# Extra filler matmuls on TensorE through the sparse-attention phase, written into spare PSUM columns of projection slots

A Trainium2 kernel in raw Bass, reviewed for correctness before it was run.

## The reference

~~~python
import math
import jax, jax.numpy as jnp
from jax import lax
import numpy as np
D_MODEL = 1024
BATCH = 1
SEQ = 512
DEPTH = 2
DEC_BATCH = 1
DEC_SEQ = 32
PAST_LEN = 256
CHUNK = 64
HEAD_DIM = 64
N_HEADS_A = 8
N_HEADS_B = 8
WIDTH_A = N_HEADS_A * HEAD_DIM
WIDTH_B = N_HEADS_B * HEAD_DIM
MIX_WIDTH = WIDTH_A + WIDTH_B
IDX_HEADS = 8
IDX_DIM = 64
TOPK_MAX = 256
Q_BLOCK = 128
N_BUCKETS = 32
T5_MAX_DISTANCE = 128
D_FF = 2816
CONV_WIDTH = 3
EPS = 1e-6
PROJ_SPLITS = (WIDTH_A, WIDTH_A, WIDTH_A, WIDTH_B, WIDTH_B, WIDTH_B, IDX_HEADS * IDX_DIM, IDX_DIM, IDX_HEADS)
PROJ_WIDTH = 3 * WIDTH_A + 3 * WIDTH_B + IDX_HEADS * IDX_DIM + IDX_DIM + IDX_HEADS
kernel_name = "hybrid_stickbreaking_dsa_convffn_step"
def rms_norm(x, g):
    xf = x.astype(jnp.float32)
    y = xf * lax.rsqrt(jnp.mean(xf * xf, axis=-1, keepdims=True) + EPS)
    return (y * g.astype(jnp.float32)).astype(x.dtype)
def split_cols(a, sizes):
    out, start = [], 0
    for s in sizes:
        out.append(a[..., start:start + s])
        start += s
    return out
def to_blocks(a, bs):
    B, T = a.shape[:2]
    return a.reshape((B, T // bs, bs) + a.shape[2:]).swapaxes(0, 1)
def from_blocks(a):
    a = a.swapaxes(0, 1)
    return a.reshape((a.shape[0], a.shape[1] * a.shape[2]) + a.shape[3:])
def t5_bucket(rel):
    half = N_BUCKETS // 2
    max_exact = half // 2
    base = jnp.where(rel > 0, half, 0)
    n = jnp.abs(rel)
    large = max_exact + (jnp.log(jnp.maximum(n, 1).astype(jnp.float32) / max_exact)
                         / math.log(T5_MAX_DISTANCE / max_exact) * (half - max_exact)).astype(jnp.int32)
    large = jnp.minimum(large, half - 1)
    return base + jnp.where(n < max_exact, n, large)
def stick_breaking(q, k, v, q_pos, k_pos):
    B, T, H, dh = q.shape
    bs = min(Q_BLOCK, T)
    scale = dh ** -0.5
    def block(args):
        qb, pb = args
        z = jnp.einsum('bqhd,bkhd->bhqk', qb, k).astype(jnp.float32) * scale
        causal = (k_pos[None, :] < pb[:, None])[None, None]
        log_beta = jax.nn.log_sigmoid(z)
        log_1mb = jnp.where(causal, jax.nn.log_sigmoid(-z), 0.0)
        between = lax.cumsum(log_1mb, axis=3, reverse=True) - log_1mb
        w = jnp.where(causal, jnp.exp(log_beta + between), 0.0)
        return jnp.einsum('bhqk,bkhd->bqhd', w.astype(v.dtype), v)
    out = lax.map(block, (to_blocks(q, bs), q_pos.reshape(T // bs, bs)))
    return from_blocks(out)
def indexed_sparse_attention(q, k, v, qi, ki, wi, q_pos, k_pos, rel_bias, top_k):
    B, T, H, dh = q.shape
    L = k.shape[1]
    bs = min(Q_BLOCK, T)
    kf = k.reshape(B, L, H * dh)
    vf = v.reshape(B, L, H * dh)
    gather = jax.vmap(lambda a, i: a[i])
    def block(args):
        qb, qib, wib, pb = args
        s = jax.nn.relu(jnp.einsum('bqhd,bkd->bqhk', qib, ki).astype(jnp.float32) * IDX_DIM ** -0.5)
        score = jnp.einsum('bqhk,bqh->bqk', s, wib.astype(jnp.float32) * IDX_HEADS ** -0.5)
        admissible = (k_pos[None, :] // CHUNK) <= (pb[:, None] // CHUNK)
        score = jnp.where(admissible[None], score, -jnp.inf)
        _, idx = lax.top_k(score, top_k)
        sel_pos = k_pos[idx]
        valid = (sel_pos // CHUNK) <= (pb[None, :, None] // CHUNK)
        ks = gather(kf, idx).reshape(B, bs, top_k, H, dh)
        vs = gather(vf, idx).reshape(B, bs, top_k, H, dh)
        logits = jnp.einsum('bqhd,bqkhd->bqhk', qb, ks).astype(jnp.float32) * dh ** -0.5
        bias = rel_bias[t5_bucket(sel_pos - pb[None, :, None])].astype(jnp.float32)
        logits = logits + jnp.swapaxes(bias, 2, 3)
        logits = jnp.where(valid[:, :, None, :], logits, -jnp.inf)
        p = jax.nn.softmax(logits, axis=-1)
        return jnp.einsum('bqhk,bqkhd->bqhd', p.astype(vs.dtype), vs)
    out = lax.map(block, (to_blocks(q, bs), to_blocks(qi, bs), to_blocks(wi, bs), q_pos.reshape(T // bs, bs)))
    return from_blocks(out)
def conv_ffn(h, conv_state, w_up, conv_w, conv_b, w_down):
    T = h.shape[1]
    u = h @ w_up
    ext = jnp.concatenate([conv_state, u], axis=1)
    c = conv_b
    for i in range(CONV_WIDTH):
        c = c + ext[:, i:i + T] * conv_w[i]
    a, g = jnp.split(c, 2, axis=-1)
    y = (jax.nn.silu(g) * a) @ w_down
    return y, ext[:, ext.shape[1] - (CONV_WIDTH - 1):]
def trunk_layer(x, q_pos, caches, top_k, rel_bias, norm1, w_in, q_norm, k_norm, w_out, norm2, w_up, conv_w, conv_b, w_down):
    B, T, _ = x.shape
    h = rms_norm(x, norm1)
    a_q, a_k, a_v, b_q, b_k, b_v, i_q, i_k, i_w = split_cols(h @ w_in, PROJ_SPLITS)
    a_q = a_q.reshape(B, T, N_HEADS_A, HEAD_DIM)
    a_k = a_k.reshape(B, T, N_HEADS_A, HEAD_DIM)
    a_v = a_v.reshape(B, T, N_HEADS_A, HEAD_DIM)
    b_q = rms_norm(b_q.reshape(B, T, N_HEADS_B, HEAD_DIM), q_norm)
    b_k = rms_norm(b_k.reshape(B, T, N_HEADS_B, HEAD_DIM), k_norm)
    b_v = b_v.reshape(B, T, N_HEADS_B, HEAD_DIM)
    i_q = i_q.reshape(B, T, IDX_HEADS, IDX_DIM)
    new_rows = (a_k, a_v, b_k, b_v, i_k)
    if caches is None:
        ka, va, kb, vb, ki = new_rows
        conv_state = jnp.zeros((B, CONV_WIDTH - 1, 2 * D_FF), x.dtype)
    else:
        ka, va, kb, vb, ki = [jnp.concatenate([c, r], axis=1) for c, r in zip(caches[:5], new_rows)]
        conv_state = caches[5]
    k_pos = jnp.arange(ka.shape[1], dtype=jnp.int32)
    o_a = stick_breaking(a_q, ka, va, q_pos, k_pos)
    o_b = indexed_sparse_attention(b_q, kb, vb, i_q, ki, i_w, q_pos, k_pos, rel_bias, top_k)
    x = x + jnp.concatenate([o_a.reshape(B, T, WIDTH_A), o_b.reshape(B, T, WIDTH_B)], axis=-1) @ w_out
    f, conv_new = conv_ffn(rms_norm(x, norm2), conv_state, w_up, conv_w, conv_b, w_down)
    return x + f, new_rows + (conv_new,)
def setup_inputs(seed: int = 0) -> dict:
    key = jax.random.key(seed)
    ks = jax.random.split(key, 20)
    f32 = jnp.float32
    nrm = lambda k, shape, s=1.0: jax.random.normal(k, shape, f32) * s
    return {
        "x_prompt": nrm(ks[0], (BATCH, SEQ, D_MODEL)),
        "x_sample": nrm(ks[1], (DEC_BATCH, DEC_SEQ, D_MODEL)),
        "cache_a_k": nrm(ks[2], (DEPTH, DEC_BATCH, PAST_LEN, N_HEADS_A, HEAD_DIM)),
        "cache_a_v": nrm(ks[3], (DEPTH, DEC_BATCH, PAST_LEN, N_HEADS_A, HEAD_DIM)),
        "cache_b_k": nrm(ks[4], (DEPTH, DEC_BATCH, PAST_LEN, N_HEADS_B, HEAD_DIM)),
        "cache_b_v": nrm(ks[5], (DEPTH, DEC_BATCH, PAST_LEN, N_HEADS_B, HEAD_DIM)),
        "cache_idx_k": nrm(ks[6], (DEPTH, DEC_BATCH, PAST_LEN, IDX_DIM)),
        "state_ffn_conv": nrm(ks[7], (DEPTH, DEC_BATCH, CONV_WIDTH - 1, 2 * D_FF)),
        "rel_bias": nrm(ks[8], (N_BUCKETS, N_HEADS_B), 0.5),
        "norm1": 1.0 + nrm(ks[9], (DEPTH, D_MODEL), 0.01),
        "w_in": nrm(ks[10], (DEPTH, D_MODEL, PROJ_WIDTH), D_MODEL ** -0.5),
        "q_norm": 1.0 + nrm(ks[11], (DEPTH, HEAD_DIM), 0.01),
        "k_norm": 1.0 + nrm(ks[12], (DEPTH, HEAD_DIM), 0.01),
        "w_out": nrm(ks[13], (DEPTH, MIX_WIDTH, D_MODEL), MIX_WIDTH ** -0.5),
        "norm2": 1.0 + nrm(ks[14], (DEPTH, D_MODEL), 0.01),
        "w_up": nrm(ks[15], (DEPTH, D_MODEL, 2 * D_FF), D_MODEL ** -0.5),
        "conv_w": nrm(ks[16], (DEPTH, CONV_WIDTH, 2 * D_FF), CONV_WIDTH ** -0.5),
        "conv_b": nrm(ks[17], (DEPTH, 2 * D_FF), 0.01),
        "w_down": nrm(ks[18], (DEPTH, D_FF, D_MODEL), D_FF ** -0.5),
    }
def reference(x_prompt, x_sample, cache_a_k, cache_a_v, cache_b_k, cache_b_v, cache_idx_k, state_ffn_conv,
              rel_bias, norm1, w_in, q_norm, k_norm, w_out, norm2, w_up, conv_w, conv_b, w_down):
    t_p = x_prompt.shape[1]
    t_s = x_sample.shape[1]
    past = cache_a_k.shape[2]
    pos_p = jnp.arange(t_p, dtype=jnp.int32)
    pos_s = past + jnp.arange(t_s, dtype=jnp.int32)
    topk_p = min(TOPK_MAX, t_p // 4)
    topk_s = min(TOPK_MAX, (past + t_s) // 4)
    yp, ys = x_prompt, x_sample
    p_states, s_states = [], []
    for l in range(DEPTH):
        lw = (rel_bias, norm1[l], w_in[l], q_norm[l], k_norm[l], w_out[l], norm2[l], w_up[l], conv_w[l], conv_b[l], w_down[l])
        yp, st_p = trunk_layer(yp, pos_p, None, topk_p, *lw)
        caches = (cache_a_k[l], cache_a_v[l], cache_b_k[l], cache_b_v[l], cache_idx_k[l], state_ffn_conv[l])
        ys, st_s = trunk_layer(ys, pos_s, caches, topk_s, *lw)
        p_states.append(st_p)
        s_states.append(st_s)
    stk = lambda sts, i: jnp.stack([s[i] for s in sts], axis=0)
    p_a_k, p_a_v, p_b_k, p_b_v, p_idx_k, p_conv = [stk(p_states, i) for i in range(6)]
    s_a_k, s_a_v, s_b_k, s_b_v, s_idx_k, s_conv = [stk(s_states, i) for i in range(6)]
    return (yp, ys, p_a_k, p_a_v, p_b_k, p_b_v, p_idx_k, p_conv, s_a_k, s_a_v, s_b_k, s_b_v, s_idx_k, s_conv)
_drawn_inputs = setup_inputs
def setup_inputs(seed=0):
    import zlib
    import numpy as np
    out = dict(_drawn_inputs(seed))
    spreads = {}
    factors = {'q_norm': 8.0, 'k_norm': 6.074, 'norm2': 3.924, 'conv_b': 4.445}
    for name, (base, spread) in spreads.items():
        noise = np.random.default_rng([zlib.crc32(name.encode()), seed]).standard_normal(out[name].shape)
        drawn = base * np.exp(spread * noise) if base else spread * noise
        out[name] = __import__('jax').numpy.asarray(drawn.astype(out[name].dtype))
    for name, factor in factors.items():
        out[name] = (out[name] * factor).astype(out[name].dtype)
    return out
~~~

## The kernel before

This version passed the check below.

Parts that the change does not touch are left out, as marked.

~~~python
from contextlib import ExitStack
import math
import numpy as np
import concourse.bass as bass
from concourse import mybir
F32 = mybir.dt.float32
F32R = mybir.dt.float32r
BF16 = mybir.dt.bfloat16
ALU = mybir.AluOpType
ACT = mybir.ActivationFunctionType
P = 128
DM, SEQ, DEPTH, DEC, PAST = 1024, 512, 2, 32, 256
CHUNK, HD, NH, IDX_HEADS = 64, 64, 8, 8
DFF = 2816
EPS = 1e-6
N_BUCKETS, T5_MAX = 32, 128
TOK = SEQ + DEC
HALF = TOK // 2
KT = DM // P
PAIRS = NH // 2
QB = SEQ // P
KS = PAST + DEC
SKB = 3
TOPK_P = min(256, SEQ // 4)
TOPK_S = min(256, (PAST + DEC) // 4)
FT = DFF // P
PARTS = [8, 8, FT - 16]
UFT = 2 * FT
BIG = float(2.0 ** 100)
OUTSIDE = -3.0e38
TAKEN = -3.35e38
TAKEN_MAX = -3.2e38
EARLY = 3
AHEAD = KT - 2
X_CHUNKS = 4
LINE = 640
REL0 = 511
ZCAP = 40.0
COLS = [SEQ - c * P for c in range(QB)]
WOFF = [sum((b + 1) * P for b in range(c)) for c in range(QB + 1)]
def t5_bucket_of(rel):
    half, exact = N_BUCKETS // 2, N_BUCKETS // 4
    base = half if rel > 0 else 0
    n = abs(rel)
    if n < exact:
        return base + n
    large = exact + int(np.float32(np.log(np.float32(n / exact)) / np.float32(math.log(T5_MAX / exact)))
                        * np.float32(half - exact))
    return base + min(large, half - 1)
def constants():
    k, q = np.arange(P)[:, None], np.arange(P)[None, :]
    ident = (k == q)
    f = np.stack([ident, np.ones((P, P)), (k // HD == q // HD), (k + q == P - 1)]).astype(np.float32)
    neg = np.stack([-(k >= q).astype(np.float32), -np.ones((P, P))]).astype(np.float32)
    rep = (k % DEC == q % DEC) & (k < DEC)
    b = np.stack([ident, np.where(k >= q, -BIG, 0.0), rep]).astype(np.float32)
    hot = np.zeros((N_BUCKETS, LINE), np.float32)
    for r in range(LINE):
        hot[t5_bucket_of(r - REL0), r] = 1.0
    return f, neg, b, hot
class Events:
    def __init__(self, sem, keys, by=1):
        by_layer = keys if isinstance(keys, dict) else {l: keys for l in range(DEPTH)}
        self.sem = sem
        self.nth = {}
        for l in range(DEPTH):
            for k in by_layer[l]:
                assert (l, k) not in self.nth
                self.nth[(l, k)] = (len(self.nth) + 1) * by
        self.total = len(self.nth) * by
    def at(self, layer, key):
        return self.nth[(layer, key)]
    def last(self, layer, key):
        return self.nth[(layer - 1, key)]
def product(kind, i):
    return [("G", kind, i, 0), ("G", kind, i, 1)]
B_TILES = [(2 * p + e, b) for p in range(PAIRS) for b in range(QB) for e in range(2)] + [("s", 0), ("s", 1)]
def a_phase():
    fill = [("aq", 1), ("ak", 1), ("aq", 2), ("ak", 2), ("aq", 3), ("ak", 3), ("bv", 0), ("bv", 1), ("bv", 2)]
    halves = [half for u in fill for half in product(*u)]
    turn, leave = [("T", "av", PAIRS - 1), ("T", "ak", 0)], []
    def take():
        half = halves.pop(0)
        if half[3] == 1:
            leave.append(("E", *half[1:3]))
        return [half]
    def left():
        unit = leave.pop(0)
        if unit[1] in ("ak", "bv"):
            turn.append(("T", *unit[1:]))
        return [unit]
    def turned():
        return [turn.pop(0)] if turn else []
    s = []
    for h in range(NH - 2):
        s += [("AZ", h), ("AP", h)] + ([("AW", h // 2 - 1)] if h % 2 == 0 and h else []) + take() + take() + left() + [("TOPK", 1 + h % 2), ("AS", h)]
        s += (turned() if h % 2 == 0 else []) + [("AX", h)] + (turned() if h % 2 == 0 else [])
        s += take() + (left() if h % 2 else [])
        if h == NH - 3:
            s += turned()
    assert not halves and not leave
    bq, bk, bq1 = product("bq", 0), product("bk", 0), product("bq", 1)
    s += [("AZ", 6), ("AP", 6), ("AW", 2)] + turn + [bq[0], bq[1], ("E", "bq", 0), ("S", "bq", 0), ("AS", 6), ("AX", 6)]
    s += [("N", "bq", 0), ("Y", "bq", 0), bk[0], ("M", "bq", 0), ("W", "bq", 0), ("AZ", 7), ("AP", 7), bk[1], bq1[0]]
    s += [("E", "bk", 0), ("S", "bk", 0), ("TOPK", 1), ("AS", 7), ("AX", 7), ("N", "bk", 0), ("Y", "bk", 0), ("TOPK", 1)]
    s += [("ASZ",), ("AW", 3), bq1[1], ("ASP",), ("E", "bq", 1), ("ASS",), ("M", "bk", 0), ("W", "bk", 0), ("S", "bq", 1), product("bk", 1)[0], ("ASV",)]
    return s
def b_phase():
    n = len(B_TILES) // 2
    first, half, after = ({j: [] for j in range(n + 1)} for _ in range(3))
    for q in range(PAIRS - 1):
        p, j = q + 1, QB * q
        k = product("bk", p)
        first[j] += [("N", "bq", p), ("BR", j), ("Y", "bq", p), ("M", "bq", p)]
        half[j] += [k[0]] if q else []
        after[j] += [("W", "bq", p)]
        first[j + 1] += [("BR", j + 1)]
        half[j + 1] += [k[1], ("E", "bk", p)]
        after[j + 1] += [("S", "bk", p)]
        first[j + 2] += [("N", "bk", p), ("BR", j + 2), ("Y", "bk", p), ("M", "bk", p)]
        first[j + 3] += [("T", "bk", p - 1), ("BR", j + 3), ("W", "bk", p)]
        if p < PAIRS - 1:
            later = product("bq", p + 1)
            half[j + 2] += [later[0]]
            half[j + 3] += [later[1], ("E", "bq", p + 1)]
            after[j + 3] += [("S", "bq", p + 1)]
    last = QB * (PAIRS - 1)
    value = product("bv", PAIRS - 1)
    half[last - 1] += [value[0]]
    half[last] += [value[1], ("E", "bv", PAIRS - 1)]
    first[last] += [("T", "bk", PAIRS - 1)]
    first[last + 1] += [("T", "bv", PAIRS - 1)]
    half[last + 1] += [("G", "wo", 0, 0)]
    half[last + 3] += [("G", "wo", 1, 0)]
    for j in range(last, n):
        first[j] += [("BR", j)]
    for j in range(9):
        after[j] += [("TOPK", 1)]
    for j in range(KT // 2):
        after[9 + j // 2] += [("O", j)]
    s = []
    for j in range(n + 1):
        if j < n:
            s += [("BL", j), ("BX", 2 * j), ("BX", 2 * j + 1)]
        s += first[j] + half[j]
        if j >= 2 and B_TILES[2 * j - 4][1] == QB - 1:
            s += [("BV", (j - 2) // QB)]
        if j:
            s += [("BT", 2 * j - 2), ("BT", 2 * j - 1)]
        s += after[j]
    s += [("BV", "s")]
    return s
def layer_steps(l):
    halves = product("ik", 0)
    norm = [("R", 1), ("Y", "R", 1), ("M", "R", 1), ("E", "ik", 0)]
    s = [("LK", "i"), halves[0], halves[1], ("LG",)]
    s += product("iq", 0) + norm if l == 0 else norm + product("iq", 0)
    s += [("E", "iq", 0)] + product("iq", 1) + [("E", "iq", 1), ("kci",), ("LK", "a"), ("T", "ik", 0), ("IDX", 0, 0)]
    for p, unit in enumerate((("iq", 2), ("iq", 3), ("av", 0))):
        halves = product(*unit)
        s += [halves[0], ("IDX", p, 1), halves[1], ("E", *unit), ("IDX", p + 1, 0)]
    halves = product("av", 1)
    s += [("kc", "a"), ("LK", "b"), halves[0], ("IDX", PAIRS - 1, 1), halves[1]]
    flips = [[("flip", i) for i in range(a, b)] if l == 0 else [] for a, b in ((0, 4), (4, 8), (8, 10))]
    s += [("T", "av", 0), ("E", "av", 1), ("TOPK", 1)] + flips[0]
    s += product("av", 2) + [("T", "av", 1), ("E", "av", 2), ("kc", "b"), ("LK", "p"), ("TOPK", 1)] + flips[1]
    s += product("aq", 0) + flips[2] + [("T", "av", 2), ("E", "aq", 0), ("TOPK", 1)] + product("ak", 0) + [("E", "ak", 0), ("TOPK", 1)]
    s += product("av", 3) + [("E", "av", 3), ("par",), ("TOPK", 1)]
    s += a_phase()
    s += b_phase()
    s += [("O", j) for j in range(KT // 2, KT)]
    s += [("G", "wo", 0, 1), ("E", "wo", 0), ("X", 2, 0), ("G", "wo", 1, 1), ("E", "wo", 1), ("X", 2, 1)]
    for m in range(2, KT):
        s += product("wo", m) + [("E", "wo", m), ("X", 2, m)]
    f = 0
    for part, n in enumerate(PARTS):
        for j in range(n):
            if f + j == 0:
                s += product("ua", 0) + [("R", 2), ("Y", "R", 2), ("M", "R", 2), ("E", "ua", 0)]
            elif j:
                s += product("ua", f + j) + [("E", "ua", f + j)]
            s += product("ug", f + j) + [("E", "ug", f + j)]
            if j < n - 1:
                s += [("F", f + j)]
        f += n
        last = part == len(PARTS) - 1
        if not last:
            s += product("ua", f) + [("F", f - 1), ("E", "ua", f)]
        else:
            s += [("F", f - 1)]
        down = [product("wd", part * KT + m) for m in range(KT)]
        if last:
            down[0:2] = [[down[0][0], down[1][0], down[0][1]], [down[1][1]]]
        for m in range(KT):
            s += down[m]
            if last and l == DEPTH - 1 and m:
# ... lines 197 to 225 left out
def ring_before(i, n, slots, total=None):
    if i >= slots:
        return True, i - slots
    return False, max(j for j in range(n) if j % slots == i % slots)
def trunk(nc, io, out):
    units, steps = schedule()
    NU = len(units)
    unit_no = {u: n for n, u in enumerate(units)}
    RAW, SPLIT = 2, 2
# ... lines 235 to 257 left out
    with ctx:
        def sb(name, shape, dt=F32):
            return ctx.enter_context(nc.sbuf_tensor(name, shape, dt))
        def sem(name):
            return ctx.enter_context(nc.semaphore(name))
        x_t = sb("x_t", [P, KT, TOK])
        h_hi = sb("h_hi", [P, KT, TOK], F32R)
        h_lo = sb("h_lo", [P, KT, TOK], F32R)
        with ExitStack() as early:
            def eb(name, shape, dt=F32):
                return early.enter_context(nc.sbuf_tensor(name, shape, dt))
# ... lines 269 to 271 left out
        with ExitStack() as pro:
            x_nat = pro.enter_context(nc.sbuf_tensor("x_nat", [P, QB, DM], F32))
            xs_nat = pro.enter_context(nc.sbuf_tensor("xs_nat", [DEC, DM], F32))
# ... lines 275 to 294 left out
        ident, ones, head_ones, anti = (cf[:, i, :] for i in range(4))
        neg_tri_r, neg_ones_r = cr[:, 0, :], cr[:, 1, :]
        neg_tri, neg_ones = neg_tri_r.bitcast(F32), neg_ones_r.bitcast(F32)
        ident_b, causal_b, rep_b = (cb[:, i, :] for i in range(3))
        with ExitStack() as same:
            work = same.enter_context(nc.sbuf_tensor("work", [P, WOFF[QB]], F32))
# ... lines 301 to 322 left out
        U = TOK + 4
# ... lines 324 to 328 left out
        g_ps = [ctx.enter_context(nc.psum_tensor(f"g_ps{i}", [P, 2, 512], F32)) for i in range(2)]
        a_pair = [ctx.enter_context(nc.psum_tensor(f"a_ps{i}", [P, 2, 512], F32)) for i in range(2)]
        a_ps = [a_pair[i // 2][:, i % 2, :] for i in range(4)]
        slots = g_ps + a_pair
        def gslot(l, key):
            return slots[slot_of[(l, key)]]
        line_dram = nc.dram_tensor("bias_line", (NH, LINE), F32, kind="Internal").ap()
# ... lines 336 to 350 left out
        x_split = ev("x_split", x_keys)
        x_new = ev("x_new", [("wo", m) for m in range(KT)] + [("wd", m) for m in range(3 * KT)])
        xg_done = ev("xg_done", x_keys)
        norms = [("R", 1)] + [(k, 0) for k in ("bq", "bk")] + [(k, p) for p in range(1, PAIRS) for k in ("bq", "bk")] + [("R", 2)]
        sq_done = ev("sq_done", of_layers(lambda st: st[0] == "S"))
        sqx_done = ev("sqx_done", [("R", 1), ("R", 2)])
# ... lines 357 to 361 left out
        t_done = ev("t_done", of_layers(lambda st: st[0] == "T"))
        rows_out = ev("rows_out", [("ik",)] + [(n, p) for n in ("ak", "bk") for p in range(PAIRS)], 32)
        v_out = ev("v_out", ["a", "b"], 48)
        ikdup = ev("ikdup", ["i"], 32)
        kc_done = ev("kc_done", ["i", "a", "b"])
        IB = QB + 1
# ... lines 368 to 421 left out
        def gview(l, key, parts=P):
            return gslot(l, key)[0:parts, :, 0:HALF]
        def halves(ap):
            return ap.rearrange("p (a b) -> p a b", a=2)
# ... lines 426 to 432 left out
        def unit_source(l, n):
            kind, i = units[n]
            if kind in ("wo",):
                src = io["w_out"][l][:, i * P:(i + 1) * P]
            elif kind == "ua":
# ... lines 438 to 444 left out
            else:
                W = NH * HD
                at = {"aq": 0, "ak": W, "av": 2 * W, "bq": 3 * W, "bk": 4 * W, "bv": 5 * W, "iq": 6 * W, "ik": 7 * W}[kind]
                w = HD + IDX_HEADS if kind == "ik" else P
                src = io["w_in"][l][:, at + i * P:at + i * P + w]
            return src.rearrange("(k p) c -> p k c", p=P)
        q_use = [("iq", p) for p in range(PAIRS)] + [("aq", p) for p in range(PAIRS)] + [("bq", p) for p in range(PAIRS)]
        k_use = [("ik", 0)] + [("ak", p) for p in range(PAIRS)] + [("bk", p) for p in range(PAIRS)]
        def q_slot(kind, p):
            return q_use.index((kind, p)) % 2
        def k_slot(kind, p):
            return k_use.index((kind, p)) % 2
        def rows_source(kind, p):
            if kind in ("av", "bv"):
                return (nraw, vb)[p % 2][:]
            return k_t[:, k_slot(kind, p), :]
# ... lines 461 to 466 left out
        ZB = [(0, 512), (512, 512), (1024, 256)]
        SPLIT_W = [512, COLS[1], 256]
# ... lines 469 to 495 left out
        def x_high(act, which, j):
            act.activation(prob_f(j), x_t[:, j, :], ACT.Copy, scale=gains[:, which - 1, j:j + 1])
            act.drain()
            act.activation(h_hi[:, j, :], prob_f(j), ACT.Copy).then_inc(xg_done.sem, 1)
        def squares(dve, j):
            part, total = sq[:, 0, :], sq[:, 1, :]
# ... lines 502 to 510 left out
        def x_low(pool, j):
            pool.tensor_tensor(h_lo[:, j, :], prob_f(j), h_hi[:, j, :].bitcast(F32), ALU.subtract).then_inc(x_split.sem, 1)
        def freed(eng, l, key):
            eng.sem_inc(g_free[slot_of[(l, key)]].sem, 1)
# ... lines 515 to 612 left out
        def _(sp):
# ... lines 614 to 624 left out
            for l, st in steps:
# ... lines 626 to 649 left out
                elif k == "LG":
                    sp.wait_ge(xg_done.sem, xg_done.at(l, ("X", 1, KT - 1)))
                    if l:
                        sp.wait_ge(r_done.sem, r_done.last(l, ("bk", PAIRS - 1)))
                    sp.dma_start(gains[:], io["gains"][l]).then_inc(gains_in.sem, 16)
                    sp.dma_start(qk_gain[:], io["qk_gain"][l]).then_inc(gains_in.sem, 16)
# ... lines 656 to 704 left out
        def _(act):
# ... lines 706 to 711 left out
            for l, st in steps:
# ... lines 713 to 721 left out
                elif k == "X":
# ... lines 723 to 731 left out
                    else:
                        act.wait_ge(gains_in.sem, gains_in.at(l, "g"))
                        act.wait_ge(x_new.sem, x_new.at(l, ("wo", j)))
                        act.wait_ge(g_full.sem, g_full.at(l, ("G", "bk", PAIRS - 1)))
                    if i >= 2:
                        act.wait_ge(x_split.sem, x_split.at(*x_order[i - 2]))
# ... lines 738 to 746 left out
                elif k == "Y":
                    act.wait_ge(v_done.sem, v_done.at(l, st[1:]))
                    if st[1:] == ("bq", 0):
                        act.wait_ge(g_full.sem, g_full.at(l, ("T", "bv", 1)))
                    act.activation(vb[:], va[:], ACT.Ln)
                    act.drain()
                    act.activation(vb[:], vb[:], ACT.Exp, scale=-0.5).then_inc(y_done.sem, 1)
                elif k == "T":
                    kind, p = st[1], st[2]
                    act.wait_ge(g_full.sem, g_full.at(l, st))
                    g = gslot(l, st)
                    if kind in ("av", "bv"):
                        cols = slice(p * P, (p + 1) * P)
                        if p == 0 and kind == "av":
                            if l:
                                act.wait_ge(g_full.sem, g_full.last(l, ("G", "wd", 3 * KT - 1)))
                            if l:
                                act.wait_ge(v_out.sem, v_out.last(l, "b"))
                        if kind == "bv":
                            act.wait_ge(o_full.sem, o_full.at(l, ("a", p)))
                            act.wait_ge(v_out.sem, v_out.at(l, "a"))
# ... lines 768 to 881 left out
                elif k == "F":
# ... lines 883 to 892 left out
                    if j == 0:
                        if part:
                            act.wait_ge(g_full.sem, g_full.at(l, ("G", "wd", part * KT - 1)))
                        else:
                            act.wait_ge(g_full.sem, g_full.at(l, ("G", "wo", KT - 1)))
                    for lo, src in ((0, cbuf["ua"][:, 0:SEQ]), (SEQ, cbuf["ua"][:, SEQ + 2:U - 2])):
                        ins = act.activation(act_hi[:, j, lo:lo + (SEQ if lo == 0 else DEC)], src, ACT.Copy)
                    ins.then_inc(a_hi.sem, 1)
                elif k == "tail":
                    act.wait_ge(g_full.sem, g_full.at(l, st))
                    act.wait_ge(rows_out.sem, rows_out.at(l, row_keys[-1]))
                    g = gslot(l, st)
                    ins = act.activation(tail_nat[:], g[0:UFT, 0, :].rearrange("p (a c) -> p a c", a=4), ACT.Copy)
                    act.drain()
# ... lines 907 to 913 left out
                elif k == "YT":
                    m = st[1]
                    cols = slice(m * P, (m + 1) * P)
                    g = gslot(l, st)
                    act.wait_ge(g_full.sem, g_full.at(l, st))
                    act.activation(y_rows[:, :, cols], g[:, 0, :].rearrange("p (t c) -> p t c", t=QB), ACT.Copy)
# ... lines 920 to 924 left out
        def _(pe):
            pe.wait_ge(pro_in, 112)
            for i in range(2):
                mm = pe.matmul(g_ps[0][0:NH, i, 0:LINE // 2], wts[0:N_BUCKETS, 0:NH], work[0:N_BUCKETS, i * LINE // 2:(i + 1) * LINE // 2], start=True, stop=True)
            mm.then_inc(pro_full, 1)
            for j in range(KT):
# ... lines 931 to 938 left out
            for l, st in steps:
                k = st[0]
                if st[:3] in used:
                    g = gslot(l, st[:3])
                    if not (k == "G" and st[3] == 1):
                        slot = slot_of[(l, st[:3])]
# ... lines 945 to 956 left out
                if k == "G":
# ... lines 958 to 963 left out
                    for j in range(st[3] * kt // 2, (st[3] + 1) * kt // 2):
                        xh, xl = h_hi[:, j, :], h_lo[:, j, :]
                        if kind == "ik":
                            pe.wait_ge(x_split.sem, x_split.at(l, ("X", 1, j)))
                        if (kind, i) == ("ua", 0):
                            pe.wait_ge(x_split.sem, x_split.at(l, ("X", 2, j)))
                        if kind == "wd":
                            xh, xl = act_hi[:, j, :], act_lo[:, j, :]
                            if i % KT == 0:
                                pe.wait_ge(a_lo.sem, a_lo.at(l, sum(PARTS[:i // KT]) + j))
                        if kind == "wo":
                            xh, xl = o_high(j), act_hi[:, j, :]
                            if i < 2:
                                pe.wait_ge(o_split.sem, o_split.at(l, j))
                        for a in range(2):
                            mov = slice(a * HALF, (a + 1) * HALF)
                            pe.matmul(g[0:c, a, 0:HALF], w_hi[:, s, j, 0:c], xh[:, mov], start=(j == 0), stop=False)
                            pe.matmul(g[0:c, a, 0:HALF], w_hi[:, s, j, 0:c], xl[:, mov], start=False, stop=False)
                        for a in range(2):
                            mov = slice(a * HALF, (a + 1) * HALF)
                            mm = pe.matmul(g[0:c, a, 0:HALF], w_lo[:, s, j, 0:c], xh[:, mov], start=False, stop=(j == kt - 1))
                    if st[3] == 1:
                        mm.then_inc(g_full.sem, 1)
                elif k == "par":
                    pe.wait_ge(par_in.sem, par_in.at(l, "p"))
                    for i in range(6):
                        mm = pe.transpose(g[:, 0, i * UFT:(i + 1) * UFT], par_nat[:, i, :], ident[0:UFT, 0:UFT])
                    mm.then_inc(g_full.sem, 1)
                elif k == "kc":
                    pe.wait_ge(cache_in[st[1]].sem, cache_in[st[1]].at(l, "k"))
                    for p in range(PAIRS):
                        for t in range(2):
                            mm = pe.transpose(g[:, p // 2, (p % 2) * 256 + t * P:(p % 2) * 256 + (t + 1) * P], cache[:, t, p * P:(p + 1) * P], ident)
                    mm.then_inc(g_full.sem, 1)
                elif k == "kci":
                    pe.wait_ge(cache_in["i"].sem, cache_in["i"].at(l, "k"))
                    for t in range(2):
                        mm = pe.transpose(g[:, 0, t * P:(t + 1) * P], cache[:, t, 0:P], ident)
                    mm.then_inc(g_full.sem, 1)
                elif k == "R":
                    if st[1] == 1:
                        if l:
                            pe.wait_ge(g_free[2].sem, g_free[2].last(l, slot_last[(2, l - 1)]))
                        pe.wait_ge(sqx_done.sem, sqx_done.at(l, st))
                    else:
                        pe.wait_ge(b_max.sem, b_max.at(l, btiles[-1]))
                        pe.wait_ge(sqx_done.sem, sqx_done.at(l, st))
                    for a in range(2):
                        mm = pe.matmul(a_ps[a][:, 0:HALF], ones, sq[:, 1, a * HALF:(a + 1) * HALF], start=True, stop=True)
                    mm.then_inc(r_full.sem, 1)
                elif k == "N":
                    st = ("S", *st[1:])
                    pe.wait_ge(sq_done.sem, sq_done.at(l, st))
                    for a in range(2):
                        mm = pe.matmul(g[:, a, 0:HALF], head_ones, sq_slot(st)[:, a * HALF:(a + 1) * HALF], start=True, stop=True)
                    mm.then_inc(g_full.sem, 1)
                elif k == "T":
                    kind, p = st[1], st[2]
                    if kind == "bk":
                        pe.wait_ge(r_done.sem, r_done.at(l, ("bk", p)))
                    else:
                        pe.wait_ge(e_done.sem, e_done.at(l, ("E", kind, p)))
                    c = HD + IDX_HEADS if kind == "ik" else P
                    src = rows_source(kind, p)[0:c]
                    for t in range(QB):
                        pe.transpose(g[:, 0, t * P:t * P + c], src[:, t * P:(t + 1) * P], ident[0:c, 0:c])
                    pe.transpose(g[0:DEC, 1, 0:c], src[:, SEQ:TOK], ident[0:c, 0:c]).then_inc(g_full.sem, 1)
                elif k == "tail":
                    pe.wait_ge(a_hi.sem, a_hi.at(l, FT - 1))
                    for j in range(4):
                        mm = pe.transpose(g[0:UFT, 0, j * P:(j + 1) * P], tails[:, j, :], ident)
                    mm.then_inc(g_full.sem, 1)
                elif k == "IDX":
                    p = st[1]
                    pe.wait_ge(e_done.sem, e_done.at(l, ("E", "iq", p)))
                    if st[1:] == (0, 0):
                        pe.wait_ge(ikdup.sem, ikdup.at(l, "i"))
                        pe.wait_ge(kc_done.sem, kc_done.at(l, "i"))
                        if l:
                            pe.wait_ge(o_out.sem, o_out.last(l, ("b", "s")))
                        pe.wait_ge(v_done.sem, v_done.at(l, ("R", 1)))
                        if l:
                            pe.wait_ge(g_free[3].sem, g_free[3].last(l, slot_last[(3, l - 1)]))
                        else:
                            pe.wait_ge(g_free[3].sem, g_free[3].at(l, ("G", "iq", 1)))
                    for b in idx_blocks(st[2]):
                        q0, w, nq = idx_shape(b)
                        for e in range(2):
                            i = itiles.index((p, b, e))
                            r = slice(e * HD, (e + 1) * HD)
                            if i >= 4:
                                pe.wait_ge(i_relu.sem, i_relu.at(l, itiles[i - 4 + (1 - e)]))
                            keys = ik_t[r, 0:w] if b < QB else iks_t[r, 0:w]
                            pe.matmul(a_ps[i % 4][0:nq, 0:w], q_t[r, q_slot("iq", p), q0:q0 + nq], keys, start=True, stop=True).then_inc(i_full.sem, 1)
                elif k == "AZ":
                    h = st[1]
# ... lines 1060 to 1068 left out
                    for c in range(QB):
                        z = z_view(c)
                        pe.matmul(z, ks[:, c * P:(c + 1) * P], q[:, c * P:SEQ], start=(c < 3), stop=False, skip_group_check=True)
                    for c in range(QB):
                        z = z_view(c)
                        mm = pe.matmul(z[:, 0:P], ident_b, causal_b, start=False, stop=False, skip_group_check=True)
                    mm.then_inc(az_full.sem, 1)
                elif k == "AS":
                    h = st[1]
                    pe.wait_ge(a_sp.sem, a_sp.at(l, (h, 1)))
                    last = w_view(work, QB - 1)
                    pe.matmul(z_view(3), neg_tri, last, start=False, stop=False, skip_group_check=True)
                    for c in (2, 1, 0):
                        pe.wait_ge(s_hi.sem, s_hi.at(l, (h, c)))
                        z = z_view(c)
                        pe.matmul(z[:, (3 - c) * P:], neg_ones, last, start=False, stop=False, skip_group_check=True)
                        for d in range(c, QB - 1):
                            mask = neg_tri_r if d == c else neg_ones_r
                            pe.matmul(z[:, (d - c) * P:], mask, w_view(sp_hi, d), start=False, stop=False, skip_group_check=True)
                    for c in (2, 1, 0):
                        if c == 2:
# ... lines 1090 to 1093 left out
                        for d in range(c, QB - 1):
                            mask = neg_tri_r if d == c else neg_ones_r
                            mm = pe.matmul(z[:, (d - c) * P:], mask, w_view(sp_lo, d), start=False, stop=(c == 0 and d == QB - 2), skip_group_check=True)
                    mm.then_inc(as_full.sem, 1)
                elif k == "flip":
# ... lines 1099 to 1103 left out
                    if i >= 4:
                        pe.wait_ge(pro_turned, i - 3)
                    pe.matmul(turn_ps(i)[:, 0:w], anti, b, start=True, stop=True).then_inc(pro_turn, 1)
                elif k == "YT":
                    m = st[1]
# ... lines 1109 to 1116 left out
                elif k in ("ASZ", "ASS", "ASV"):
                    zs = [a_ps[0][:, 0:256], a_ps[0][:, 256:512], a_ps[1][0:DEC, 0:256]]
                    if k == "ASZ":
# ... lines 1120 to 1122 left out
                        for kb in range(SKB):
                            for p in range(PAIRS):
                                w = P if kb < 2 else DEC
                                pe.matmul(zs[kb][:, p * 64:(p + 1) * 64], ks_t["a"][:, p, kb * P:kb * P + w], q_smp[:, p, :, :],
                                          start=(p == 0 and kb != 1), stop=False, skip_group_check=True)
                        for h in range(NH):
                            mm = pe.matmul(zs[2][:, h * DEC:(h + 1) * DEC], ident_b[0:DEC, 0:DEC], causal_b[0:DEC, 0:DEC], start=False, stop=False, skip_group_check=True)
                        mm.then_inc(az_full.sem, 1)
                    elif k == "ASS":
                        pe.wait_ge(a_sp.sem, a_sp.at(l, ("s", 1)))
                        sps = [work[:, 0:256], work[:, 256:512], work[0:DEC, 512:768]]
                        pe.matmul(zs[0], neg_tri, sps[0], start=False, stop=False, skip_group_check=True)
                        pe.matmul(zs[0], neg_ones, sps[1], start=False, stop=False, skip_group_check=True)
                        pe.matmul(zs[0], neg_ones[0:DEC, :], sps[2], start=False, stop=False, skip_group_check=True)
                        pe.matmul(zs[1], neg_tri, sps[1], start=False, stop=False, skip_group_check=True)
                        pe.matmul(zs[1], neg_ones[0:DEC, :], sps[2], start=False, stop=True, skip_group_check=True)
                        pe.matmul(zs[2], neg_tri[0:DEC, 0:DEC], sps[2], start=False, stop=True, skip_group_check=True).then_inc(as_full.sem, 1)
                    else:
                        pe.wait_ge(a_w.sem, a_w.at(l, "s"))
# ... lines 1142 to 1148 left out
                elif k == "BL":
# ... lines 1150 to 1159 left out
                    if pair[0][0] == "s":
                        pe.wait_ge(kc_done.sem, kc_done.at(l, "b"))
                        pe.wait_ge(tk_done.sem, tk_done.at(l, "s"))
                        for half in range(2):
                            z = a_ps[half][:, 0:w]
                            for r in range(2):
                                p = 2 * half + r
                                pe.matmul(z[r * 64:(r + 1) * 64, :], q_smp[:, p, :, :], ks_t["b"][:, p, :], start=True, stop=False, skip_group_check=True)
                            pe.matmul(z, rep_b[0:DEC, :], excl_s[:], start=False, stop=True, skip_group_check=True).then_inc(bl_full.sem, 1)
                    else:
                        p = pair[0][0] // 2
                        if b == 0:
                            pe.wait_ge(r_done.sem, r_done.at(l, ("bk", p)))
                        for e in range(2):
                            r = slice(e * HD, (e + 1) * HD)
                            pe.matmul(a_ps[e][:, 0:w], q_t[r, q_slot("bq", p), b * P:(b + 1) * P], k_t[r, k_slot("bk", p), 0:w], start=True, stop=False)
                        for e in range(2):
                            pe.matmul(a_ps[e][:, 0:w], ident_b, excl[:, WOFF[b]:WOFF[b] + w], start=False, stop=True).then_inc(bl_full.sem, 1)
                elif k == "BT":
                    i = st[1]
# ... lines 1180 to 1192 left out
                    mm.then_inc(bt_full.sem, 1)
                elif k == "BV":
                    if st[1] != "s":
                        pe.wait_ge(bt_out.sem, bt_out.at(l, (2 * st[1] + 1, QB - 1)))
# ... lines 1197 to 1209 left out
        def _(dve):
# ... lines 1211 to 1221 left out
            for l, st in steps:
                k = st[0]
                if k == "par":
                    dve.wait_ge(g_full.sem, g_full.at(l, st))
                    dve.wait_ge(gains_in.sem, gains_in.at(l, "g"))
                    dve.tensor_copy(par[:].rearrange("p a f -> p (a f)"), gslot(l, st)[:, 0, 0:6 * UFT])
                    dve.tensor_scalar(qk_gain[:, 0:1], qk_gain[:, 0:1], HD ** -0.5, None, ALU.mult)
                    dve.drain()
                    freed(dve, l, st)
                elif k == "kc":
                    dve.wait_ge(g_full.sem, g_full.at(l, st))
                    if l:
                        dve.wait_ge(o_full.sem, o_full.last(l, (st[1], "s")))
                    g = gslot(l, st)
                    for a in range(2):
                        dve.tensor_copy(ks_t[st[1]][:, 2 * a:2 * a + 2, 0:PAST], g[:, a, :].rearrange("p (b k) -> p b k", b=2))
# ... lines 1238 to 1240 left out
                elif k == "kci":
                    dve.wait_ge(g_full.sem, g_full.at(l, st))
                    if l:
                        dve.wait_ge(i_full.sem, i_full.last(l, itiles[-1]))
                    dve.tensor_copy(iks_t[:, 0:PAST], gslot(l, st)[:, 0, 0:PAST])
                    dve.drain()
                    dve.sem_inc(kc_done.sem, 1)
                    freed(dve, l, st)
                elif k in ("N", "R"):
# ... lines 1250 to 1252 left out
                    else:
                        dve.wait_ge(r_full.sem, r_full.at(l, st))
                        for a in range(2):
                            dve.tensor_scalar(va[:, a * HALF:(a + 1) * HALF], a_ps[a][:, 0:HALF], 1.0 / DM, EPS, ALU.mult, ALU.add)
                    dve.drain()
                    dve.sem_inc(v_done.sem, 1)
                    if k == "N":
                        freed(dve, l, st)
                elif k == "X":
                    if st == ("X", 2, 0):
                        dve.wait_ge(g_full.sem, g_full.at(l, ("N", "bk", PAIRS - 1)))
                    if st[1] == 1 and l == 0:
                        j = st[2]
# ... lines 1266 to 1289 left out
                elif k == "W":
# ... lines 1291 to 1301 left out
                    else:
                        k_free(dve, l, "bk", p)
                        dve.scalar_tensor_tensor(k_t[:, k_slot("bk", p), :], norm_raw("bk"), qk_gain[:, 1:2], vb[:], ALU.mult, ALU.mult)
                        dve.drain()
                        dve.tensor_copy(ks_t["b"][:, p, PAST:KS], k_t[:, k_slot("bk", p), SEQ:TOK])
                    dve.drain()
                    dve.sem_inc(r_done.sem, 1)
                elif k == "E":
# ... lines 1310 to 1312 left out
                    if kind in ("iq", "aq"):
                        q_free(dve, l, kind, p)
                        dve.scalar_tensor_tensor(halves(q_t[:, q_slot(kind, p), :]), g, HD ** -0.5, halves(rstd[:]), ALU.mult, ALU.mult)
                        if kind == "aq":
# ... lines 1317 to 1320 left out
                            for e in range(2):
                                r = slice(e * HD, (e + 1) * HD)
                                dve.tensor_copy(q_smp[r, p, e, :], q_t[r, q_slot(kind, p), SEQ:TOK])
                    elif kind in ("ik", "av", "bv", "ak"):
                        if kind in ("ik", "ak"):
                            k_free(dve, l, kind, p)
# ... lines 1327 to 1343 left out
                    elif kind in ("bq", "bk"):
                        if (kind, p) == ("bq", 0):
                            dve.wait_ge(g_full.sem, g_full.at(l, ("T", "bv", 2)))
                        else:
                            dve.wait_ge(sq_done.sem, sq_done.at(l, sq_keys[sq_keys.index(("S", kind, p)) - 1]))
# ... lines 1349 to 1495 left out
_OUT = [("y_p", (1, SEQ, DM)), ("y_s", (1, DEC, DM)),
# ... lines 1497 to 1502 left out
def kernel(**inputs):
# ... lines 1504 to 1515 left out
    for name, a in data.items():
        arrays["in_" + name] = a
        io[name] = nc.dram_tensor("in_" + name, a.shape, mybir.dt.from_np(a.dtype), kind="ExternalInput").ap()
    out = {}
    for name, shape in _OUT:
        ap = nc.dram_tensor("out_" + name, shape, F32, kind="ExternalOutput").ap()
# ... lines 1522 to 1532 left out
~~~

## The change

The sparse-attention phase leaves TensorE waiting on ScalarE and VectorE, so its clock can fall back to half rate before the next projections. The change adds "Z" steps that issue short runs of throwaway matmuls at five places in that phase. Each run uses operands already on chip and writes columns `HALF:SEQ` of a projection slot that TensorE already owns, columns that no product or reader uses. No semaphore or buffer is added.

~~~diff
--- before.py
+++ after.py
@@ -73,8 +73,10 @@
     def last(self, layer, key):
         return self.nth[(layer - 1, key)]
 def product(kind, i):
     return [("G", kind, i, 0), ("G", kind, i, 1)]
+IDLE = {1: (18, ("bk", 1)), 12: (18, ("bv", PAIRS - 1)), 15: (6, ("wo", 0))}
+IDLE_END, IDLE_OUT = (10, ("wo", 0)), (14, ("wo", 1))
 B_TILES = [(2 * p + e, b) for p in range(PAIRS) for b in range(QB) for e in range(2)] + [("s", 0), ("s", 1)]
 def a_phase():
     fill = [("aq", 1), ("ak", 1), ("aq", 2), ("ak", 2), ("aq", 3), ("ak", 3), ("bv", 0), ("bv", 1), ("bv", 2)]
     halves = [half for u in fill for half in product(*u)]
@@ -139,17 +141,19 @@
     for j in range(KT // 2):
         after[9 + j // 2] += [("O", j)]
     s = []
     for j in range(n + 1):
+        if j in IDLE:
+            s += [("Z", *IDLE[j])]
         if j < n:
             s += [("BL", j), ("BX", 2 * j), ("BX", 2 * j + 1)]
         s += first[j] + half[j]
         if j >= 2 and B_TILES[2 * j - 4][1] == QB - 1:
             s += [("BV", (j - 2) // QB)]
         if j:
             s += [("BT", 2 * j - 2), ("BT", 2 * j - 1)]
         s += after[j]
-    s += [("BV", "s")]
+    s += [("Z", *IDLE_END), ("BV", "s"), ("Z", *IDLE_OUT)]
     return s
 def layer_steps(l):
     halves = product("ik", 0)
     norm = [("R", 1), ("Y", "R", 1), ("M", "R", 1), ("E", "ik", 0)]
@@ -1010,8 +1014,12 @@
                         pe.wait_ge(sqx_done.sem, sqx_done.at(l, st))
                     for a in range(2):
                         mm = pe.matmul(a_ps[a][:, 0:HALF], ones, sq[:, 1, a * HALF:(a + 1) * HALF], start=True, stop=True)
                     mm.then_inc(r_full.sem, 1)
+                elif k == "Z":
+                    idle = gslot(l, ("G", *st[2]))
+                    for _ in range(st[1]):
+                        pe.matmul(idle[:, 1, HALF:SEQ], neg_ones_r, h_hi[:, 0, HALF:SEQ], start=True, stop=True, skip_group_check=True)
                 elif k == "N":
                     st = ("S", *st[1:])
                     pe.wait_ge(sq_done.sem, sq_done.at(l, st))
                     for a in range(2):
~~~

## The check

The check is the build for the chip, then a run in the instruction-level simulator with its race detector on. The run must end, and the outputs must be finite and agree with the reference within bounds. The ways it can end:

A. it passes
B. a data race: two accesses to the same memory (SBUF, PSUM or DRAM) that nothing orders, a PSUM bank conflict among them
C. a semaphore race: a wait that different increments can meet, or an increment or clear that is not ordered with a wait and can change what the wait sees
D. deadlock or hang: instructions wait on each other for ever, whether the build finds the cycle, the simulator stops, or the run times out
E. NaN or inf turns up in an output or on the way
F. wrong values: finite, but they differ from the reference by more than the check allows
G. a read of memory that was never written or still holds another tile's data, or an access out of bounds
H. the build refuses the kernel: no space, an operand or instruction that the hardware rules do not allow, or a check of the builder such as low-precision accumulation
I. the chip stops the program with an error

## The review, before the run

**Where the Z steps land.** This matters most, because each one borrows the slot of a named product.
- `("bk", 1)` at j=1: `a_phase` ends with `product("bk", 1)[0], ("ASV",)`. For q=0, `half[0]` gets nothing and `half[1]` gets `k[1]`. Z is emitted at the top of j=1, between the two halves.
- `("bv", 3)` at j=12: `last` is 12, `half[11]` holds `value[0]` and `half[12]` holds `value[1]`. Z is again between the halves.
- `("wo", 0)` at j=15 and at `IDLE_END`: its first half is in `half[13]`. `("G", "wo", 0, 1)` comes only after `b_phase`.
- `("wo", 1)` at `IDLE_OUT`: its first half is in `half[15]` and its second follows later.

In all five places the product is half accumulated. That makes slot ownership safe, since PE has already passed the `g_free` wait and no reader starts before `g_full`. It also means an accumulation group is open in the bank.

**PSUM written-bits.** This place deserves the least trust. A slot is `[P, 2, 512]` fp32, so each `a` is exactly one 2 KiB bank. The product writes `g[0:c, a, 0:HALF]`, columns 0 to 271. Z writes `idle[:, 1, HALF:SEQ]`, columns 272 to 511 of the same bank and all 128 partitions, with `start=True`.

The Trainium skill's "PSUM — Partial Sum Buffer" page says that a first-flag matmul clears the written-bits of the whole bank in every quadrant it writes, not just of its own columns. The data stays, but the next matmul without the flag overwrites it.

The second half of a product begins at j=4 with `start=(j == 0)`, which is False. Its first matmul into bank a=1 finds the bits clear and replaces the partial sum of k-tiles 0 to 3. The later ones add to that. Bank a=0 is intact. Tokens 272 to 543 of the product therefore hold only k-tiles 4 to 7.

**Could the clear be narrower in the simulator?** The version that passed depends on a whole-bank clear. `AZ` issues `start=(c < 3)`, so c=3 has no start. Its 128 columns share a 512-wide bank with c=1's 384 (`ZB`, `SPLIT_W`). `ASZ` uses `kb != 1` in the same way for two halves of `a_ps[0]`. Those banks carry set bits from earlier products such as `IDX`, so a per-column clear would have made c=3 add to stale data. This suspicion does not close in the change's favour.

**Size of the damage.**
- `bk` 1 loses half its contraction for the last 240 prompt tokens and all 32 sample tokens, and it goes out directly as `p_b_k` and `s_b_k`.
- `bv` 3 loses the same half.
- `wo` 0 and 1 lose o-tiles 0 to 3, the whole stick-breaking half, in 256 output columns.

These are errors of the order of the values, in both layers. Everything stays finite: the norms add EPS and the softmax waits on a maximum.

**Builder checks.** `skip_group_check=True` on Z silences the check that would object to a new group in an open bank. The product's second half does not skip it. If Z's `stop=True` altered the tracked state, a complaint could come there; that is a small chance.

**Checked and found safe.**
- `h_hi[:, 0, HALF:SEQ]` was written by `X 1`. The next write, `X 2 0`, waits for `x_new` of `("wo", 0)`. That follows `G wo 0 1`, which PE issues after every Z of the layer.
- `neg_ones_r` is a constant, and `AS` already uses it as a float32r operand. The moving operand is also float32r, 240 columns, within one bank.
- The spare columns are never read, since `gview` stops at `HALF`. No other engine touches the bank while the product is open.
- `gslot(l, ("G", *st[2]))` forms the key `("G", "bk", 1)`, the same as `st[:3]` of the product.
- Z waits on nothing and increments nothing, so every semaphore count is unchanged and no cycle can form.
- The visible event lists filter by step kind or name their keys, so Z adds no event to them.

Chances: A 3%, B 2%, C 0%, D 1%, E 1%, F 89%, G 1%, H 3%, I 0%.

Forecast: F

## The result

The version gave wrong values.

~~~text
output 0 (1, 512, 1024): relative error 3.458e-01 (under 2e-2 is asked for); farthest at (0, 448, 858): -1.8849525451660156 for 42.00379180908203
output 1 (1, 32, 1024): relative error 6.503e-01 (under 2e-2 is asked for); farthest at (0, 28, 122): -43.683956146240234 for 2.266294479370117
output 2 (2, 1, 512, 8, 64): relative error 2.025e-01 (under 2e-2 is asked for); farthest at (1, 0, 369, 4, 37): 1.2167487144470215 for -0.9350346326828003
output 3 (2, 1, 512, 8, 64): relative error 2.019e-01 (under 2e-2 is asked for); farthest at (1, 0, 372, 5, 25): -0.9625831246376038 for 1.239742636680603
output 4 (2, 1, 512, 8, 64): relative error 3.279e-01 (under 2e-2 is asked for); farthest at (1, 0, 508, 2, 3): 5.346123218536377 for -15.635793685913086
output 5 (2, 1, 512, 8, 64): relative error 3.078e-01 (under 2e-2 is asked for); farthest at (0, 0, 298, 6, 49): 1.0970542430877686 for 4.208780288696289
output 6 (2, 1, 512, 64): relative error 1.982e-01 (under 2e-2 is asked for); farthest at (1, 0, 418, 11): -1.1762182712554932 for 1.0436830520629883
output 7 (2, 1, 2, 5632): relative error 3.444e-01 (under 2e-2 is asked for); farthest at (1, 0, 0, 546): 2.8570096492767334 for 9.035629272460938
output 8 (2, 1, 32, 8, 64): relative error 3.824e-01 (under 2e-2 is asked for); farthest at (1, 0, 22, 3, 44): 0.9140189290046692 for -1.6342332363128662
output 9 (2, 1, 32, 8, 64): relative error 3.846e-01 (under 2e-2 is asked for); farthest at (1, 0, 27, 4, 63): 1.2193738222122192 for -1.0674736499786377
output 10 (2, 1, 32, 8, 64): relative error 5.371e-01 (under 2e-2 is asked for); farthest at (1, 0, 10, 3, 2): -7.455855369567871 for 12.670567512512207
output 11 (2, 1, 32, 8, 64): relative error 5.073e-01 (under 2e-2 is asked for); farthest at (0, 0, 23, 6, 33): 0.9505590200424194 for 4.300431728363037
output 12 (2, 1, 32, 64): relative error 3.858e-01 (under 2e-2 is asked for); farthest at (1, 0, 20, 60): -0.7170237898826599 for 1.1201374530792236
output 13 (2, 1, 2, 5632): relative error 4.703e-01 (under 2e-2 is asked for); farthest at (1, 0, 0, 2690): -1.3270692825317383 for 8.433450698852539
~~~

## The repair

A later version passed the same check. Against the failing version:

~~~diff
--- before.py
+++ after.py
@@ -1012,19 +1012,19 @@
                     else:
                         pe.wait_ge(b_max.sem, b_max.at(l, btiles[-1]))
                         pe.wait_ge(sqx_done.sem, sqx_done.at(l, st))
                     for a in range(2):
                         mm = pe.matmul(a_ps[a][:, 0:HALF], ones, sq[:, 1, a * HALF:(a + 1) * HALF], start=True, stop=True)
                     mm.then_inc(r_full.sem, 1)
                 elif k == "Z":
                     idle = gslot(l, ("G", *st[2]))
                     for _ in range(st[1]):
-                        pe.matmul(idle[:, 1, HALF:SEQ], neg_ones_r, h_hi[:, 0, HALF:SEQ], start=True, stop=True, skip_group_check=True)
+                        pe.matmul(idle[:, 1, HALF:SEQ], neg_ones_r, h_hi[:, 0, HALF:SEQ], start=False, stop=False, skip_group_check=True)
                 elif k == "N":
                     st = ("S", *st[1:])
                     pe.wait_ge(sq_done.sem, sq_done.at(l, st))
                     for a in range(2):
                         mm = pe.matmul(g[:, a, 0:HALF], head_ones, sq_slot(st)[:, a * HALF:(a + 1) * HALF], start=True, stop=True)
                     mm.then_inc(g_full.sem, 1)
                 elif k == "T":
                     kind, p = st[1], st[2]
                     if kind == "bk":
~~~

## Why

**The fault.** The cause is the flag on the filler matmul: `pe.matmul(idle[:, 1, HALF:SEQ], neg_ones_r, h_hi[:, 0, HALF:SEQ], start=True, stop=True, skip_group_check=True)`. It writes columns 272 to 511 of bank `a=1` in a slot whose product is half done. `HALF` is 272, and the product lives in columns 0 to 271 of the same 512-column bank.

The columns are disjoint, but the effect of `start=True` is not limited to them. The Trainium skill's PSUM page says that a matmul carrying the first flag clears the written-bits of the whole 2 KiB bank in every quadrant it writes. The data stays; only the bits go.

**Order of events, for `("bv", 3)`.** TensorE issues everything here in order.
1. `half[last - 1] += [value[0]]` accumulates k-tiles 0 to 3 in both banks and sets the bits of columns 0 to 271.
2. At the top of j=12, `("Z", 18, ("bv", PAIRS - 1))` clears all bits of bank 1 and sets those of columns 272 to 511.
3. `half[last] += [value[1], ...]` starts at k-tile 4 with `start=(j == 0)` False. Its first matmul into bank 1 finds the bits clear and overwrites the partial sum. The rest adds to that.

Bank 0 keeps all eight k-tiles. Bank 1, which holds prompt tokens 272 to 511 and the 32 sample tokens, keeps only k-tiles 4 to 7. `("bk", 1)`, `("wo", 0)` and `("wo", 1)` fare the same way. `wo` 0 is hit by two runs of fillers, but the bits of its partial sum in bank 1 are already clear after the first.

**The tool's output.** Output 5, `p_b_v`, is farthest at `(0, 0, 298, 6, 49)`: layer 0, a token past 272, head 6, which belongs to pair 3. In layer 0 that product reads an input no earlier Z has touched, so the error arises in the product itself. Output 4, `p_b_k`, is farthest at token 508, head 2, which belongs to pair 1. The `a_k`, `a_v` and `idx_k` outputs, which no Z touches directly, are farthest in layer 1, as damage carried through the residual stream would be.

**The repair.** Only the Z line changes, to `start=False, stop=False`. With `start=False` no bits are cleared, so the product's partial sum survives. On the spare columns, the product's own `start` had left the bits clear. The first filler therefore overwrites there and later ones add to it, and nothing reads the result. This is a cure and not a silenced check: `skip_group_check=True` stands in both versions.

The change to `stop` is not what the argument needs, because the PSUM page says the last flag has no observable effect on hardware. No run separates it from `start=False` in the simulator.

**Not settled.** No run isolates one of the five Z runs, so their shares of each error are not known. How the tool computes its relative error is not shown. Whether the filler gains any time is not shown either.

## On a chip

It would do harm on a chip: the products would silently lose half their contraction in bank 1, with no error raised. This rests on the skill's PSUM page, which reports the whole-bank clear and the resulting overwrite as measured on trn2; this kernel itself was not run on a chip.

## The review in hindsight

The review was right. The deciding step was to place each Z between the two halves of the product whose slot it borrows, and then to set `start=True` on Z against `start=(j == 0)` in the second half. "The next matmul without the flag overwrites it" is the mechanism the result bears out.

It also tested whether the simulator might clear fewer columns, using code that had already passed. In the `ASZ` part of that argument the flags and the shared bank can be read in the printed code, though which bits earlier steps had left set depends partly on lines left out: `start=(p == 0 and kb != 1)` relies on `zs[0]`'s flag clearing the bits for `zs[1]` in the same bank. The `AZ` part infers which blocks share a bank from `ZB` and `SPLIT_W`, because `z_view` is left out, so it is the weaker half.

One flaw of wording: the line on `wo` 0 and 1 drops the limit to tokens 272 and up, which the section on written-bits had stated correctly.

## What to carry to other kernels

When a matmul is added into spare columns of a PSUM bank, ask whether an accumulation group is open there when it runs. Disjoint columns do not help, because the first flag clears the written-bits of the whole bank in the quadrants written. A filler placed between two halves of a product, in the same bank and quadrants, must not carry the first flag. Check also that nothing reads its columns, and that no later matmul without the first flag counts on finding their bits clear. Take special care where `skip_group_check=True` is set: in the failing version the only objection shown came from the comparison with the reference.
